# A change to a kernel

A Trainium2 kernel in raw Bass. Each change is traced through the code before it is run; then its result is given, and at the end why.

## The inputs

From the reference program:

~~~python
D_MODEL = 1024
BATCH = 1
SEQ = 256
DEPTH = 1
GRID_W = 64
CTX_LEN = 256
N_FOURIER_GROUPS = 4
FOURIER_GROUP_DIM = 128
FOURIER_WIDTH = N_FOURIER_GROUPS * FOURIER_GROUP_DIM
NA_HEADS = 8
HEAD_DIM = 64
NA_WIDTH = NA_HEADS * HEAD_DIM
IN_WIDTH = FOURIER_WIDTH + 3 * NA_WIDTH
WIN_ROWS = 8
WIN_COLS = 16
N_BRANCHES = 2
D_FF = 4 * D_MODEL
ROPE_THETA = 10000.0
NORM_EPS = 1e-6
N_MOD = 6
N_MEM = 256
ATT_HEADS = 4
ATT_WIDTH = ATT_HEADS * HEAD_DIM
CONV_WIDTH = 384
CONV_KERNEL = 31
CONV_PAD = CONV_KERNEL // 2
RWKV_HEADS = 6
RWKV_WIDTH = RWKV_HEADS * HEAD_DIM
MIX_WIDTH = ATT_WIDTH + CONV_WIDTH + RWKV_WIDTH
DECAY_RANK = 64
ICLR_RANK = 64
GATE_RANK = 128
RWKV_PROJ = 3 * RWKV_WIDTH + 2 * DECAY_RANK + 2 * ICLR_RANK + GATE_RANK
IN_PROJ = ATT_WIDTH + 2 * CONV_WIDTH + RWKV_PROJ
N_EXPERTS = 16
EXPERT_FF = 1024
CAPACITY_FACTOR = 2
LN_EPS = 1e-5
GN_EPS = 64e-5
L2_EPS = 1e-12
DECAY_SCALE = 0.606531
_drawn_inputs = setup_inputs
def setup_inputs(seed=0):
    out = dict(first_inputs(seed))
    for name, value in second_inputs(seed + 1).items():
        if name != "x":
            out[name + "_2"] = value
    return out
def setup_inputs(seed=0):
    import zlib
    import numpy as np
    out = dict(_drawn_inputs(seed))
    spreads = {}
    factors = {'norm1_g': 6.484,
     'norm2_g': 3.012,
     'q_norm_g': 8.0,
     'k_norm_g': 8.0,
     'rpb': 8.0,
     'norm_mem_g_2': 8.0,
     'conv_b_2': 8.0,
     'conv_ln_g_2': 15.42,
     'conv_ln_b_2': 64.0,
     'k_k_2': 26.538,
     'k_a_2': 2.788,
     'lnx_g_2': 19.476,
     'lnx_b_2': 64.0,
     'norm_ffn_g_2': 3.643,
     'r_k_2': 4.62}
    for name, (base, spread) in spreads.items():
        noise = np.random.default_rng([zlib.crc32(name.encode()), seed]).standard_normal(out[name].shape)
        drawn = base * np.exp(spread * noise) if base else spread * noise
        out[name] = __import__('jax').numpy.asarray(drawn.astype(out[name].dtype))
    for name, factor in factors.items():
        out[name] = (out[name] * factor).astype(out[name].dtype)
    return out
~~~

## The kernel

This version passes the check below. Parts that the changes do not touch are left out, as marked.

~~~python
from collections import deque
from contextlib import ExitStack
import numpy as np
# ... lines 4 to 9 stand in the diff
AX = mybir.AxisListType
DECAY = 0.606531
SLAB = 2048
PACK = [
    ("c2", 16), ("bada", 48), ("n1", 8), ("n2", 8), ("qg", 64), ("kg", 64), ("nmix", 8), ("nmem", 8),
    ("convw", 93), ("convb", 3), ("lng", 3), ("lnb", 3), ("smu", 24), ("dw0", 6), ("ia0", 6), ("kk", 3),
    ("ka", 3), ("rk", 3), ("nffn", 8), ("fing", 8), ("lnxg", 384), ("lnxb", 384), ("wr", 128),
    ("dup", 384), ("iup", 384), ("gup", 384),
]
CONST = [
    ("ident", 128), ("ones", 128), ("blk", 128), ("dftc", 256), ("dftn", 1024), ("cos", 128), ("sin", 128),
    ("amask", 64), ("iota", 32), ("ind2", 2),
]
LEVELS = 7
WIN2 = (5, 6, 8, 9, 4, 7, 1, 2, 3, 0)
def offsets(table):
    at, out = 0, {}
    for name, n in table:
        out[name] = (at, n)
        at += n
# ... lines 30 to 35 stand in the diff
    for s in range(4):
        order += [("gate", 2 * s), ("gate", 2 * s + 1)] + [("ada", 8 + 4 * s + q) for q in range(4)]
    order += [("fo", 0), ("fo", 1), ("ao", 0), ("ao", 1)]
    order += [("wo", s) for s in range(4)]
    order += [("mk", 0), ("mv", 0)]
    order += [("m1", s) for s in range(16)] + [("m2", s) for s in range(16)]
    order += [("win2", s) for s in WIN2]
    order += [("wo2", s) for s in range(4)]
    for e in range(17):
        if e < 16:
            order += [(n, 4 * e + 2 * kh + fh) for kh in range(2) for n in ("eg", "eu") for fh in range(2)]
        if e and e % 4 == 0:
            order += [("ed", 4 * x + 2 * kh + fh) for fh in range(2) for kh in range(2) for x in range(e - 4, e)]
    return order
class Engine:
    def __init__(self, sem):
        self.queue, self.sem, self.tick, self.passed = [], sem, 0, {}
    def wait(self, producers):
        need, left = {}, [producers]
        while left:
# ... lines 56 to 58 left out
            elif p is not None:
                left.extend(p)
        for sem, value in need.items():
            if self.passed.get(sem, 0) < value:
                self.passed[sem] = value
                self.queue.append(lambda e, s=sem, v=value: e.wait_ge(s, v))
    def run(self, fn, *producers):
        self.wait(producers)
        self.tick += 1
        self.queue.append(lambda e, f=fn, s=self.sem: f(e).then_inc(s, 1))
        return (self.sem, self.tick)
    def quiet(self, fn, *producers):
        self.wait(producers)
        self.queue.append(fn)
    def load(self, out, src, sem, value, *producers):
        self.wait(producers)
        self.queue.append(lambda e: e.dma_start(out, src).then_inc(sem, 16))
        return (sem, value)
def build(nc, xT, cT, memT, pack, bias, const, masks, w, out):
    PO, PN = offsets(PACK)
    CO, CN = offsets(CONST)
    ctx = ExitStack()
    with ctx:
        def sb(name, shape, dt=F32):
            return ctx.enter_context(nc.sbuf_tensor(name, shape, dt))
        def sem(name):
            return ctx.enter_context(nc.semaphore(name))
        NRING = 5
        AR = 144 * 256
        packt = sb("packt", [128, PN])
# ... lines 89 to 94 stand in the diff
        PE, AC, DV, PL, SP = (Engine(sem(n)) for n in ("s_pe", "s_act", "s_dve", "s_pool", "s_sp"))
        def pk(name):
            a, n = PO[name]
            return packt[:, a:a + n]
        def cn(name):
            a, n = CO[name]
            return constt[:, a:a + n]
        small_at = [0]
        def tiny(n):
            a = small_at[0]
            small_at[0] += n
            assert small_at[0] <= 820
            return small[:, a:a + n]
        def region(kb, *dims):
            n = int(np.prod(dims))
            a = int(kb * 256)
            assert a + n <= AR, (kb, dims)
            v = arena[:, a:a + n]
            names = "abcd"[:len(dims)]
            if len(dims) > 1:
# ... lines 115 to 120 stand in the diff
        def bank():
            i, readers = pool.popleft()
            return i, banks[i], readers
        def free(i, *readers):
            pool.append((i, list(readers)))
        slots = deque()
        for i in range(NRING):
            slots.append((ring[:, i * SLAB:(i + 1) * SLAB], sem(f"s_w{i}"), 0, []))
        pending = deque(slab_order())
        landed, extra = {}, []
        def refill():
            while slots and pending:
                place, s, used, readers = slots.popleft()
                name, n = pending.popleft()
                t = SP.load(place, w[name][n], s, 16 * (used + 1), readers)
                landed[(name, n)] = (place, t, s, used + 1)
        def add_slot(view, *readers):
            s = sem(f"s_x{len(extra)}")
            extra.append(s)
            slots.append((view, s, 0, list(readers)))
            return s
        def slab(name, n, k):
# ... lines 143 to 155 stand in the diff
            for j, (l, r) in enumerate(pairs):
                f = lambda e, l=l, r=r, j=j: e.matmul(dst, l, r, start=(j == 0), stop=(j == last))
                if j < last:
                    PE.quiet(f)
                else:
                    t = PE.run(f)
            return t
        def turn(dst, src, *producers):
            return PE.run(lambda e: e.transpose(dst, src, ident), *producers)
        def act(dst, src, func, *producers, bias=0.0, scale=1.0, accum=None):
            if accum is None:
                return AC.run(lambda e: e.activation(dst, src, func, bias=bias, scale=scale), *producers)
            return AC.run(lambda e: e.activation(dst, src, func, bias=bias, scale=scale, accum_out=accum),
                          *producers)
        def copy(eng, dst, src, *producers):
            if eng is AC:
                return act(dst, src, ACT.Copy, *producers)
            return eng.run(lambda e: e.tensor_copy(dst, src), *producers)
        def tt(eng, dst, a, b, op, *producers):
            return eng.run(lambda e: e.tensor_tensor(dst, a, b, op), *producers)
        def ts(eng, dst, a, s1, s2, op0, op1, *producers):
            if op1 is None:
                return eng.run(lambda e: e.tensor_scalar(dst, a, s1, None, op0), *producers)
            return eng.run(lambda e: e.tensor_scalar(dst, a, s1, s2, op0, op1), *producers)
        def stt(dst, a, s, b, op0, op1, *producers):
            return DV.run(lambda e: e.scalar_tensor_tensor(dst, a, s, b, op0, op1), *producers)
        def rsq(dst, src, scale, eps, *producers):
            a = ts(DV, dst, src, scale, eps, ALU.mult, ALU.add, *producers)
# ... lines 184 to 190 stand in the diff
        TH = region(32, 16, 256)
        BI = region(48, 64, 64)
        V = region(64, 4, 512)
        QT = region(72, 4, 256)
# ... lines 195 to 198 left out
        YF = region(96, 4, 256)
        YA = region(100, 4, 256)
        P = region(104, 3, 512)
        PT = region(110, 3, 512)
        UC = region(104, 2, 4, 256)
        CQ = region(116, 2, 64)
        SQ = region(116.5, 2, 64)
        CK = region(117, 2, 64)
# ... lines 207 to 220 stand in the diff
        a = act(c2, pk("c2"), ACT.Tanh, t_pack, scale=0.5)
        a = ts(DV, c2, c2, 0.5, 0.5, MUL, ADD, a)
        t_c2 = tt(DV, c2v[:, :, 0:2], c2.rearrange("p (k b) -> p k b", k=8),
# ... lines 224 to 230 stand in the diff
                for q in range(4):
                    f = lambda e, k=k, q=q: e.matmul(b[32 * q:32 * q + 32, :], c2v[:, 4 * kh + k, :], wv[q][0][:, k, :],
                                                     start=(kh == 0 and k == 0), stop=(kh == 1 and k == 3),
                                                     tile_position=(0, 32 * q))
                    last = PE.run(f, wv[q][1], t_c2, readers) if k == 3 or k == 0 else PE.quiet(f)
                    if k == 3:
                        done("ada", 8 * part + 4 * kh + q, last)
            return last
        def ada_end(part, i, b, last, mr_free):
            e = copy(AC, MR, b[:, :], last, mr_free)
# ... lines 241 to 247 stand in the diff
                   .to_broadcast([128, 4, 4, 2]), ADD, t)
            free(i, m)
            return t, m
# ... lines 251 to 273 stand in the diff
            a = ts(PL, gg, g, scale, 0.0, MUL, ADD, t_pack)
            o = []
            for i in range(2):
                cs = cn("cos").rearrange("p (i d) -> p i d", i=2)[:, i, :]
                sn = cn("sin").rearrange("p (i d) -> p i d", i=2)[:, i, :]
                o.append(tt(PL, dc[:, i, :], cs, gg, MUL, a, t_const))
                for x in range(2):
                    for half in range(2):
                        d, f = 32 * x + 16 * half, 32 * x + 16 * (1 - half)
                        o.append(tt(PL, ds[:, i, d:d + 16], sn[:, d:d + 16], gg[:, f:f + 16], MUL, a, t_const))
# ... lines 284 to 302 stand in the diff
            return got
        rstd = tiny(8 * 6).rearrange("p (i h) -> p i h", i=6)
        t_turned = {}
        normed = []
        def norm_rope(kind, tl, i, b, t):
# ... lines 308 to 310 left out
            bv = b[:, :].rearrange("p (h d) -> p h d", h=8)
# ... lines 312 to 315 left out
            a = DV.run(lambda e: e.tensor_reduce(r, nv, AX.X, ADD), a)
            _, a = rsq(r, r, 1.0 / 64, 1e-6, a)
            a = tt(DV, nv, bv, r.unsqueeze(2).to_broadcast([128, 8, 64]), MUL, a)
            free(i, a)
            if kind == "c":
                a = tt(PL, nv, nv, kg.unsqueeze(1).to_broadcast([128, 8, 64]), MUL, a)
            else:
                cs, sn, tabs = (CQ, SQ, t_tq) if kind == "q" else (CK, SK, t_tk)
                o = []
                for x in range(2):
                    for half in range(2):
                        d, f = 32 * x + 16 * half, 32 * x + 16 * (1 - half)
                        o.append(tt(DV, mv[:, :, d:d + 16], nv[:, :, f:f + 16],
                                    sn[:, tl, d:d + 16].unsqueeze(1).to_broadcast([128, 8, 16]), MUL, a, tabs,
                                    m_free[z % 4]))
                c = tt(PL, nv, nv, cs[:, tl, :].unsqueeze(1).to_broadcast([128, 8, 64]), MUL, o, a, tabs)
                a = tt(PL, n, n, m, ADD, c, o)
                m_free[z % 4] = a
            normed.append((kind, tl, n, a))
        def turn_rows(kind, tl, n, a):
            j, p, rd = bank()
            for c in range(4):
                t = turn(p[:, c * 128:(c + 1) * 128], n[:, c * 128:(c + 1) * 128], a, rd)
            at = tl + (2 if kind == "c" else 0)
            dst = (QT if kind == "q" else KT)[:, :, at * 128:(at + 1) * 128]
            e = copy(AC, dst, p[:, :].rearrange("p (c t) -> p c t", c=4), t)
            free(j, e)
            t_turned[(kind, tl)] = e
        got = rows((4, 5), (0, 1, 2, 3))
        gq = rows((2, 3), (0, 1))
        for tl in range(4):
            norm_rope("k" if tl < 2 else "c", tl % 2, *got[tl])
        for tl in range(2):
            norm_rope("q", tl, *gq[tl])
        got = rows((6, 7), (0, 1, 2, 3))
        t_v = []
        for tl in range(4):
            i, b, t = got[tl]
# ... lines 354 to 366 stand in the diff
            t_f.append(e)
        for z in normed:
            turn_rows(*z)
        dc = cn("dftc")
        dn = cn("dftn").rearrange("p (s m t) -> p s m t", s=2, m=2)
        t_u = []
        for m in range(2):
            for g2 in range(2):
                i, b, rd = bank()
                for j in range(2):
                    t = mm(b[:, j * 256:(j + 1) * 256], [(FT[:, 2 * g2 + j, m * 128:(m + 1) * 128], dc)],
                           t_f[g2], t_const, rd)
                e = copy(DV, UC[:, m, 2 * g2:2 * g2 + 2, :], b[:, :].rearrange("p (j t) -> p j t", j=2), t)
                free(i, e)
                t_u.append(e)
        t_yf = []
        for g2 in range(2):
            i, b, rd = bank()
            for j in range(2):
                g = 2 * g2 + j
                t = mm(b[:, j * 256:(j + 1) * 256],
                       [(UC[:, m, g, s * 128:(s + 1) * 128], dn[:, s, m, :]) for m in range(2) for s in range(2)],
                       t_u, rd)
            e = copy(DV, YF[:, 2 * g2:2 * g2 + 2, :], b[:, :].rearrange("p (j t) -> p j t", j=2), t)
            free(i, e)
            t_yf.append(e)
# ... lines 393 to 403 stand in the diff
            t_th[s] = ts(PL, TH[:, 2 * s:2 * s + 2, :], TH[:, 2 * s:2 * s + 2, :], 0.5, 0.5, MUL, ADD, e)
        late = {"free": t_mr, "mod": []}
        def ada_step(part, kh):
            if kh == 0:
                late["bank"] = bank()
            i, b, rd = late["bank"]
            last = ada(part, kh, b, rd)
            if kh:
                late["free"], m = ada_end(part, i, b, last, late["free"])
                late["mod"].append(m)
        filler = deque()
# ... lines 415 to 419 left out
        units = [(h, qt) for h in range(8) for qt in range(2)]
# ... lines 421 to 424 left out
        pt_free = [t_uc_read] * 3
        held = {}
        def att_scores(u):
            h, qt = units[u]
            c, r0 = h // 2, 64 * (h % 2)
            i, b, rd = bank()
            q = QT[r0:r0 + 64, c, qt * 128:(qt + 1) * 128]
            t = mm(b[:, :], [(q, KT[r0:r0 + 64, c, :])], list(t_turned.values()), rd)
            t = tt(DV, b[:, 0:256], b[:, 0:256], BIv[:, 2 * h + qt, :], ADD, t, t_bm)
            t = DV.run(lambda e: e.tensor_reduce(stat[:, 0, u:u + 1], b[:, :], AX.X, ALU.max, negate=True), t)
# ... lines 435 to 439 left out
        def att_turn(u):
# ... lines 441 to 445 left out
            e = copy(AC if u % 2 else DV, PT[:, u % 3, :], b[:, :], x, pt_free[u % 3])
            free(i, e)
            held[u] = (e, t2)
        def att_out(u):
            h, qt = units[u]
            e, t2 = held.pop(u)
            i, b, rd = bank()
            x = mm(b[:, 0:64],
                   [(PT[:, u % 3, j * 128:(j + 1) * 128], V[:, j, h * 64:(h + 1) * 64]) for j in range(4)],
                   e, t_v, rd)
            pt_free[u % 3] = x
            t_o[qt].append(ts(DV, O[:, qt, h * 64:(h + 1) * 64], b[:, 0:64],
                              stat[:, 2, u:u + 1], None, MUL, None, x, t2, t_u))
            free(i, t_o[qt][-1])
        for u in range(18):
            if u < 16:
                att_scores(u)
            if filler:
                filler.popleft()()
# ... lines 465 to 468 left out
        while filler:
            filler.popleft()()
        t_mod = late["mod"]
        gs2 = tiny(8)
        t_mod = t_mod + [stt(gs2, mod[:, 32:40, 0], 1.0, pk("n2"), ADD, MUL, t_mod)]
        t_ya = []
        for qt in range(2):
# ... lines 476 to 498 stand in the diff
                                     last, t_th[n], xn1)
                        free(i, part[n])
                    else:
# ... lines 502 to 518 stand in the diff
                c = 2 * s + j
                t_x1[c] = stt(X[:, c, :], b[:, j * 256:(j + 1) * 256], mod[:, 16 + c, 0:1], X[:, c, :], MUL, ADD,
# ... lines 521 to 526 stand in the diff
            t = mm(b[:, 0:256], [(ones, sq[:, k, :]) for k in range(8)], t, rd)
            fr, t = rsq(rs, b[:, 0:256], 1.0 / 1024, 1e-6, t)
            free(i, fr)
            return t
        SQ2 = region(8, 8, 256)
# ... lines 532 to 541 stand in the diff
        wv, t = slab("mk", 0, 8)
        i, b, rd = bank()
        for j in range(2):
            last = mm(b[:, j * 256:(j + 1) * 256], [(wv[:, k, j * 128:(j + 1) * 128], MEM[:, k, :]) for k in range(8)],
                      t, t_m, rd)
        done("mk", 0, last)
        t_kh = copy(AC, KH, b[:, :].rearrange("p (j t) -> p j t", j=2), last)
        free(i, t_kh)
        wv, t = slab("mv", 0, 8)
        i, b, rd = bank()
        for j in range(2):
            last = mm(b[:, j * 256:(j + 1) * 256], [(MEM[:, k, j * 128:(j + 1) * 128], wv[:, k, :]) for k in range(8)],
                      t, t_m, rd)
        done("mv", 0, last)
        t_vh = copy(AC, VH, b[:, :].rearrange("p (j t) -> p j t", j=2), last)
        free(i, t_vh)
# ... lines 558 to 588 stand in the diff
            done("m2", s, last)
            if s % 2:
                t_x1[c] = stt(X[:, c, :], b[:, 0:256], mod[:, 40 + c, 0:1], X[:, c, :], MUL, ADD, last, t_mod)
                free(i, t_x1[c])
# ... lines 593 to 599 stand in the diff
        GA = region(71, 3, 256)
        U = region(136, 3, 288)
        CA = region(139.5, 3, 256)
        CSQ = region(10, 3, 256)
        RAW = region(83.5, 4, 258)
        QH = region(88, 2, 256)
        P2 = region(90, 2, 512)
# ... lines 607 to 619 stand in the diff
        t_val = [None] * 3
# ... lines 621 to 632 stand in the diff
                bv = b[:, j * 256:(j + 1) * 256]
                if c < 2:
                    t_q2[c] = copy(AC, QH[:, c, :], bv, last)
                    o.append(t_q2[c])
                elif c < 5:
                    t_val[c - 2] = copy(AC, VAL[:, c - 2, :], bv, last, t_mlp)
                    o.append(t_val[c - 2])
                elif c < 8:
                    t_ga[c - 5] = act(GA[:, c - 5, :], bv, ACT.Tanh, last, t_mlp, scale=0.5)
                    o.append(t_ga[c - 5])
                else:
                    c -= 8
                    r = RAW[:, c % 4, :]
                    e = copy(AC, r[:, 1:257], bv, last, raw_free[c % 4])
                    x = act(PF[:, c, :], bv, ACT.Copy, last, t_c0, t_mlp, scale=c0[:, c:c + 1])
                    o += [e, x]
                    x = stt(PF[:, c, :], r[:, 0:256], smu[:, 0, c:c + 1], PF[:, c, :], MUL, ADD, e, x, zz)
# ... lines 650 to 665 stand in the diff
            for k in range(1, 31):
                for c in range(3):
                    t_cv[c] = stt(CA[:, c, :], U[:, c, k:k + 256], cw[:, c, k:k + 1], CA[:, c, :], MUL, ADD, t_cv[c])
                if k % 2 == 0:
# ... lines 670 to 674 left out
        def mem_head(h):
            c, r0 = h // 2, 64 * (h % 2)
            i, b, rd = bank()
            bv = b[:, :].rearrange("p (q m) -> p q m", q=2)
            for q in range(2):
                t = mm(bv[:, q, :], [(QH[r0:r0 + 64, c, q * 128:(q + 1) * 128], KH[r0:r0 + 64, c, :])],
                       t_q2, t_kh, rd)
            m = s2[:, 0, h, :]
            a = DV.run(lambda e: e.tensor_reduce(m, bv, AX.X, ALU.max), t)
            a = ts(DV, s2[:, 1, h, :], m, -0.125, None, MUL, None, a)
            pv = P2[:, h % 2, :].rearrange("p (q m) -> p q m", q=2)
            x = [act(pv[:, q, :], bv[:, q, :], ACT.Exp, a, pf2[h % 2], scale=0.125, bias=s2[:, 1, h, q:q + 1],
# ... lines 687 to 690 left out
            for j in range(4):
                t = turn(b[:, j * 128:(j + 1) * 128], P2[:, h % 2, j * 128:(j + 1) * 128], x, rd)
            pf2[h % 2] = t
            e = copy(AC, PT2[:, h % 2, :], b[:, :], t, ptf2[h % 2])
# ... lines 695 to 704 left out
        def mem_end():
            i, b, rd = bank()
            for q in range(2):
                for c in range(2):
                    t = turn(b[:, (c * 2 + q) * 128:(c * 2 + q + 1) * 128], O2S[:, q, c * 128:(c + 1) * 128], t_o2, rd)
            e = copy(AC, MIX[:, 0:2, :], b[:, :].rearrange("p (c t) -> p c t", c=2), t)
# ... lines 711 to 721 left out
        Y = region(106, 2, 384)
# ... lines 723 to 728 left out
        XX = [region(64 + 18 * d, 6, 2, 128) for d in range(2)]
        LN = [region(70 + 18 * d, 6, 2, 128) for d in range(2)]
        MQ = [region(76 + 18 * d, 6, 2, 128) for d in range(2)]
# ... lines 732 to 741 stand in the diff
            a = ts(DV, KK[:, c, :], PF[:, 3 + c, :], pk("kk")[:, c:c + 1], None, MUL, None, t_pf[3 + c], t_mlp)
            s = act(LW[:, c, :], KK[:, c, :], ACT.Square, a)
            i, b, rd = bank()
            t = mm(b[:, 0:256], [(cn("blk"), LW[:, c, :])], s, rd)
# ... lines 746 to 748 left out
        t_rrk = [ts(DV, RRK[:, c, :], PF[:, c, :], pk("rk")[:, c:c + 1], None, MUL, None, t_pf[c]) for c in range(3)]
        t_wd = act(PF[:, 9, :], PF[:, 9, :], ACT.Tanh, t_pf[9])
        a = act(PF[:, 11, :], PF[:, 11, :], ACT.Tanh, t_pf[11], scale=0.5)
        t_sg = ts(PL, PF[:, 11, :], PF[:, 11, :], 0.5, 0.5, MUL, ADD, a)
        t_vn = []
        for m in range(2):
            i, b, rd = bank()
            for c in range(3):
                t = turn(b[:, c * 128:(c + 1) * 128], PF[:, 6 + c, m * 128:(m + 1) * 128], t_pf[6 + c], rd)
            e = copy(AC, VN[:, m, :], b[:, 0:384], t)
# ... lines 759 to 764 left out
        def up(name, src, d, dst, bias, *producers):
            o = []
            for c in range(3):
                i, b, rd = bank()
                t = mm(b[:, 0:256], [(pk(name)[64 * d:64 * d + 64, c * 128:(c + 1) * 128], src[64 * d:64 * d + 64, :])],
                       rd, *producers[:1])
                e = act(dst[:, c, :], b[:, 0:256], ACT.Tanh, t, t_hw, *producers[1:], scale=0.5,
                        bias=bias[:, 3 * d + c:3 * d + c + 1])
# ... lines 773 to 776 left out
        for d in range(2):
# ... lines 778 to 780 left out
            sc = [DV.run(lambda e, c=c, m=m: e.tensor_tensor_scan(
# ... lines 782 to 965 left out
        i, b, rd = bank()
# ... lines 967 to 971 left out
        i, b, rd = bank()
# ... lines 973 to 983 left out
        i, b, rd = bank()
# ... lines 985 to 1000 left out
        for m in range(2):
# ... lines 1002 to 1013 left out
            _, r = rsq(rs, rs, 1.0 / 64, 64e-5, s)
# ... lines 1015 to 1031 left out
        for s in range(4):
            wv, t = slab("wo2", s, 8)
# ... lines 1034 to 1053 left out
        t_r = norm(X, t_x3, SQ2, RS4, last)
        t_h3 = [stt(H3[:, k, :], X[:, k, :], pk("nffn")[:, k:k + 1], RS4, MUL, MUL, t_r) for k in range(8)]
        wr = pk("wr").rearrange("p (k e) -> p k e", k=8)
        i, b, rd = bank()
# ... lines 1058 to 1077 left out
        i, b, rd = bank()
# ... lines 1079 to 1092 left out
        i, b, rd = bank()
# ... lines 1094 to 1121 left out
        def gate_up(e):
            i, b, rd = bank()
            for kh in range(2):
                wv = [slab(n, 4 * e + 2 * kh + fh, 4) for n in ("eg", "eu") for fh in range(2)]
# ... lines 1126 to 1137 left out
        def hidden(e, i, b, last):
# ... lines 1139 to 1145 left out
            bv = b[:, :].rearrange("p (c n) -> p c n", c=4)
# ... lines 1147 to 1152 left out
        def down(g):
            ev = []
            es_ = range(4 * g, 4 * g + 4)
            for fh in range(2):
                i, b, rd = bank()
                for kh in range(2):
                    wv = [slab("ed", 4 * e + 2 * kh + fh, 4) for e in es_]
# ... lines 1160 to 1208 left out
        t_r = norm(X, t_x4, SQ2, RS4)
        OUT = H3
        s_out = sem("s_out")
# ... lines 1212 to 1214 left out
        SP.wait([(s_out, 32)])
# ... lines 1216 to 1218 left out
        def _(e):
# ... lines 1220 to 1222 left out
        def _(e):
# ... lines 1224 to 1226 left out
        def _(e):
# ... lines 1228 to 1230 left out
        def _(e):
# ... lines 1232 to 1234 left out
        def _(e):
            for f in SP.queue:
                f(e)
def shape_constants():
# ... lines 1239 to 1247 left out
    at = np.where(d[None] < 32, (t // 64)[:, None], (t % 64)[:, None])
# ... lines 1249 to 1258 left out
    const = np.concatenate([np.asarray(o[name], np.float32).reshape(128, n) for name, n in CONST], 1)
# ... lines 1260 to 1265 left out
    masks = np.concatenate(m + up + [p[:, None] > p[None], p[:, None] >= p[None]], 1).astype(np.float32)
    return np.ascontiguousarray(const), np.ascontiguousarray(masks)
def kernel(**inputs):
# ... lines 1269 to 1281 left out
    pk = {
# ... lines 1283 to 1296 left out
    pack = np.ascontiguousarray(np.concatenate([pk[n].reshape(128, c) for n, c in PACK], 1))
# ... lines 1298 to 1300 left out
    bias = a["rpb"][0][:, dr[:, None, :, None], dc[None, :, None, :]].reshape(8, 2, 128, 256)
    bias = np.ascontiguousarray(bias.transpose(2, 0, 1, 3).reshape(128, 4096))
    const, masks = shape_constants()
    m2 = a["w_mlp2"][0].reshape(2, 16, 128, 8, 128).transpose(3, 0, 2, 1, 4).reshape(16, 128, SLAB)
# ... lines 1305 to 1327 left out
~~~

## The check

Each version is built for the chip and then run in the instruction-level simulator with its race detector on. The run must end, and the outputs must be finite and agree with the reference within bounds. A version can fail by a data race, a semaphore race, a deadlock, NaN or inf, wrong values, a read of memory that it has not written, or a refusal by the build. The simulator fills memory that was never written with NaN and refuses most reads of bytes that still belong to an earlier tile.

## Change 1, to the kernel above

~~~diff
--- before.py
+++ after.py
@@ -4,6 +4,7 @@
 import concourse.bass as bass
 from concourse import mybir
 F32 = mybir.dt.float32
+F32R = mybir.dt.float32r
 U8 = mybir.dt.uint8
 ALU = mybir.AluOpType
 ACT = mybir.ActivationFunctionType
@@ -30,6 +31,7 @@
     return out, at
 SLABS = [("ada", 24), ("win", 8), ("gate", 8), ("fo", 2), ("ao", 2), ("wo", 4), ("m1", 16), ("m2", 16),
          ("win2", 10), ("mk", 1), ("mv", 1), ("wo2", 4), ("eg", 64), ("eu", 64), ("ed", 64)]
+HALVED = ("win", "gate", "fo", "ao", "wo", "m1", "m2", "win2")
 def slab_order():
     order = [("ada", s) for s in range(8)]
     order += [("win", s) for s in (4, 5, 2, 3, 6, 7, 0, 1)]
@@ -89,6 +91,9 @@
         constt = sb("constt", [128, CN])
         maskt = sb("maskt", [128, LEVELS * 384 + 512], U8)
         small = sb("small", [128, 820])
+        with ExitStack() as names:
+            halved = [names.enter_context(nc.sbuf_tensor(f"half{i}", [128, SLAB], F32R))
+                      for i in range(NRING + AR // SLAB)]
         ring = sb("ring", [128, NRING * SLAB])
         arena = sb("arena", [128, AR])
         banks = [ctx.enter_context(nc.psum_tensor(f"bank{i}", [128, 512], F32)) for i in range(8)]
@@ -115,6 +120,8 @@
                 v = v.rearrange(f"p ({' '.join(names)}) -> p {' '.join(names)}",
                                 **{names[i]: dims[i] for i in range(len(dims))})
             return v
+        MUL, ADD, SUB = ALU.mult, ALU.add, ALU.subtract
+        ALL = slice(None)
         ident = cn("ident")
         ones = cn("ones")
         pool = deque((i, []) for i in range(8))
@@ -143,13 +150,45 @@
             refill()
             place, t, s, used = landed[(name, n)]
             return place.rearrange("p (k n) -> p k n", k=k), t
-        retired = []
         def done(name, n, reader):
             place, t, s, used = landed.pop((name, n))
-            if retired and s is retired[0]:
-                return
+            if (name, n) in halves:
+                hi_free.append((halves[(name, n)][0], [reader]))
+            for v, x in once:
+                if s is x:
+                    hi_free.append((v, [reader]))
+                    return
             slots.append((place, s, used, [reader]))
             refill()
+        hi_free, halves = deque(), {}
+        once = [(v, add_slot(v)) for v in (region(120, SLAB), region(128, SLAB))]
+        to_cut = deque(x for x in slab_order() if x[0] in HALVED)
+        def half(v):
+            width = NRING * SLAB if v.name == "ring" else AR
+            row, at = divmod(v.offset, width)
+            assert v.ap[0][0] == width
+            return bass.AP(halved[at // SLAB + (0 if v.name == "ring" else NRING)], row * SLAB + at % SLAB,
+                           [(SLAB, v.ap[0][1])] + list(v.ap[1:]))
+        def halve(hi, v, *producers):
+            a = act(half(hi), v, ACT.Copy, *producers)
+            return [a, tt(DV, half(v), v, half(hi).bitcast(F32), SUB, a)]
+        def cut():
+            x = to_cut.popleft()
+            v, readers = hi_free.popleft()
+            place, t, _, _ = landed[x]
+            halves[x] = (v, halve(v, place, t, readers))
+        def slab2(name, n, k):
+            refill()
+            if (name, n) not in halves:
+                cut()
+            while hi_free and to_cut and to_cut[0] in landed:
+                cut()
+            hi, t = halves[(name, n)]
+            return [half(v.rearrange("p (k n) -> p k n", k=k)) for v in (hi, landed[(name, n)][0])], t
+        def three(pairs):
+            return [x for (ah, al), (bh, bl) in pairs for x in ((ah, bh), (ah, bl), (al, bh))]
+        def both(hi_lo, *at):
+            return [v[at] for v in hi_lo]
         def mm(dst, pairs, *producers):
             PE.wait(producers)
             last = len(pairs) - 1
@@ -184,7 +223,6 @@
             b = act(dst, dst, ACT.Sqrt, a)
             c = DV.run(lambda e: e.reciprocal(dst, dst), b)
             return a, c
-        MUL, ADD, SUB = ALU.mult, ALU.add, ALU.subtract
         X = region(0, 8, 256)
         C = region(8, 8, 256)
         HX = region(16, 8, 512)
@@ -207,14 +245,15 @@
         SK = region(117.5, 2, 64)
         RS = region(118, 512)
         SQR = region(32, 8, 512)
-        t_pack = AC.load(packt[:, :], pack, sem("s_pack"), 16)
+        n0 = PO["nmix"][0]
+        t_pack = AC.load(packt[:, 0:n0], pack[:, 0:n0], sem("s_pack"), 16)
         t_x = AC.load(X, xT, sem("s_x"), 16)
+        t_id = AC.load(constt[:, 0:256], const[:, 0:256], sem("s_id"), 16)
         t_c = AC.load(C, cT, sem("s_c"), 16)
-        t_const = AC.load(constt[:, :], const, sem("s_const"), 16)
-        MF = region(120, LEVELS * 384 + 512)
-        t_mask = AC.load(MF, masks, sem("s_mask"), 16)
         refill()
-        cwide = region(134.5, 256)
+        t_const = [t_id, (sem("s_const"), 16)]
+        t_pack2 = (sem("s_pack2"), 16)
+        cwide = region(100, 256)
         c2v = cwide.rearrange("p (k m) -> p k m", k=8)
         t_c2 = PL.run(lambda e: e.memset(cwide, 0.0))
         c2 = tiny(16)
@@ -224,7 +263,7 @@
                   pk("c2").rearrange("p (k b) -> p k b", k=8), MUL, a, t_c2)
         mod = tiny(96).rearrange("p (m b) -> p m b", m=48)
         bada = pk("bada")
-        MR = region(132.5, 512)
+        MR = region(118, 512)
         def ada(part, kh, b, readers):
             wv = [slab("ada", 8 * part + 4 * kh + q, 4) for q in range(4)]
             for k in range(4):
@@ -241,7 +280,7 @@
             free(i, e)
             i, b, rd = bank()
             for j in range(4):
-                t = turn(b[:, j * 128:(j + 1) * 128], MR[:, j * 128:(j + 1) * 128], e, rd, t_const)
+                t = turn(b[:, j * 128:(j + 1) * 128], MR[:, j * 128:(j + 1) * 128], e, rd, t_id)
             m = tt(DV, mod[:, 16 * part:16 * part + 16, :].rearrange("p (q j) b -> p q j b", q=4),
                    b[:, :].rearrange("p (j q m) -> p q j m", j=4, q=4)[:, :, :, 0:2],
                    bada[:, 16 * part:16 * part + 16].rearrange("p (q j) -> p q j", q=4).unsqueeze(3)
@@ -251,23 +290,28 @@
         sa = act(SQR[:, :, 0:256], X, ACT.Square, t_x)
         sc = act(SQR[:, :, 256:512], C, ACT.Square, t_c)
         bi, b, rd = bank()
-        t = mm(b[:, :], [(ones, SQR[:, k, :]) for k in range(8)], sa, sc, t_const, rd)
+        t = mm(b[:, :], [(ones, SQR[:, k, :]) for k in range(8)], sa, sc, t_id, rd)
         fr, t_rs = rsq(RS, b[:, :], 1.0 / 1024, 1e-6, t)
         free(bi, fr)
-        t_bias = AC.load(region(48, 4096), bias, sem("s_bias"), 16)
         xn0 = tt(DV, HX[:, :, 0:256], X, RS[:, 0:256].unsqueeze(1).to_broadcast([128, 8, 256]), MUL, t_rs, t_x)
         xn1 = tt(DV, HX[:, :, 256:512], C, RS[:, 256:512].unsqueeze(1).to_broadcast([128, 8, 256]), MUL, t_rs, t_c)
         ai, ab, ard = bank()
         ada(0, 0, ab, ard)
-        t_mr, t = ada_end(0, ai, ab, ada(0, 1, ab, ard), None)
+        SP.load(constt[:, 256:CN], const[:, 256:CN], *t_const[1])
+        t_mr, t = ada_end(0, ai, ab, ada(0, 1, ab, ard), [xn0, xn1])
         gs1 = tiny(16).rearrange("p (m b) -> p m b", m=8)
         t = stt(gs1, mod[:, 8:16, :], 1.0, pk("n1").unsqueeze(2).to_broadcast([128, 8, 2]), ADD, MUL, t)
         t_h = [None] * 8
+        HXH = [C, region(136, 8, 256)]
+        def hx(k, t0, t1):
+            h = t0 // 256
+            return half(HXH[h][:, k, t0 - 256 * h:t1 - 256 * h]), half(HX[:, k, t0:t1])
         for k in range(8):
             u = ts(DV, HX[:, k, 0:256], HX[:, k, 0:256], gs1[:, k, 0:1], mod[:, k, 0:1], MUL, ADD, t, xn0)
             v = act(HX[:, k, 256:512], HX[:, k, 256:512], ACT.Identity, t, xn1,
                     scale=gs1[:, k, 1:2], bias=mod[:, k, 1:2])
-            t_h[k] = [u, v]
+            t_h[k] = [
+                halve(HXH[0][:, k, :], HX[:, k, 0:256], u, xn1), halve(HXH[1][:, k, :], HX[:, k, 256:512], v)]
         qg, kg = pk("qg"), pk("kg")
         def tables(g, dc, ds, scale):
             gg = tiny(64)
@@ -284,19 +328,18 @@
             return o
         t_tq = tables(qg, CQ, SQ, 0.125)
         t_tk = tables(kg, CK, SK, 1.0)
-        t_mask = PL.run(lambda e: e.tensor_copy(maskt[:, :], MF), t_mask)
-        lent = add_slot(arena[:, 120 * 256:128 * 256], t_mask)
+        t_bias = SP.load(region(48, 4096), bias, sem("s_bias"), 16)
         t_bm = tt(PL, BI, BI, cn("amask").unsqueeze(1).to_broadcast([128, 64, 64]), ADD, t_bias, t_const)
         QNR = region(32, 6, 512)
         m_free = [None] * 4
         def rows(names, tiles):
             got = [bank() for _ in tiles]
             for h, n in enumerate(names):
-                wv, t = slab("win", n, 8)
+                wv, t = slab2("win", n, 8)
                 for ti, tl in enumerate(tiles):
                     i, b, rd = got[ti]
                     last = mm(b[:, h * 256:(h + 1) * 256],
-                              [(HX[:, k, tl * 128:(tl + 1) * 128], wv[:, k, :]) for k in range(8)],
+                              three((hx(k, tl * 128, (tl + 1) * 128), both(wv, ALL, k)) for k in range(8)),
                               t, t_h, rd)
                     got[ti] = (i, b, last)
                 done("win", n, last)
@@ -354,13 +397,15 @@
             e = copy(AC, V[:, tl, :], b[:, :], t)
             free(i, e)
             t_v.append(e)
+        hi_free.append((region(136, SLAB), [t]))
         t_f = []
         for n in range(2):
-            wv, t = slab("win", n, 8)
+            wv, t = slab2("win", n, 8)
             i, b, rd = bank()
             for j in range(2):
                 last = mm(b[:, j * 256:(j + 1) * 256],
-                          [(wv[:, k, j * 128:(j + 1) * 128], HX[:, k, 0:256]) for k in range(8)], t, t_h, rd)
+                          three((both(wv, ALL, k, slice(j * 128, (j + 1) * 128)), hx(k, 0, 256)) for k in range(8)),
+                          t, t_h, rd)
             done("win", n, last)
             e = copy(AC, FT[:, 2 * n:2 * n + 2, :], b[:, :].rearrange("p (j t) -> p j t", j=2), last)
             free(i, e)
@@ -393,11 +438,12 @@
         t_uc_read = t
         t_th = [None] * 8
         def gate_step(s):
-            wv, t = slab("gate", s, 8)
+            wv, t = slab2("gate", s, 8)
             i, b, rd = bank()
             for j in range(2):
                 last = mm(b[:, j * 256:(j + 1) * 256],
-                          [(wv[:, k, j * 128:(j + 1) * 128], HX[:, k, 0:256]) for k in range(8)], t, t_h, rd)
+                          three((both(wv, ALL, k, slice(j * 128, (j + 1) * 128)), hx(k, 0, 256)) for k in range(8)),
+                          t, t_h, rd)
             done("gate", s, last)
             e = act(TH[:, 2 * s:2 * s + 2, :], b[:, :].rearrange("p (j t) -> p j t", j=2), ACT.Tanh, last, scale=0.5)
             free(i, e)
@@ -476,23 +522,28 @@
             i, b, rd = bank()
             for c in range(4):
                 t = turn(b[:, c * 128:(c + 1) * 128], O[:, qt, c * 128:(c + 1) * 128], t_o[qt], rd)
-            e = copy(AC, YA[:, :, qt * 128:(qt + 1) * 128], b[:, :].rearrange("p (c t) -> p c t", c=4), t)
+            e = copy(AC, YA[:, :, qt * 128:(qt + 1) * 128], b[:, :].rearrange("p (c t) -> p c t", c=4), t,
+                     t_mod)
             free(i, e)
             t_ya.append(e)
+        YFH, YAH = region(112, 4, 256), region(92, 4, 256)
+        t_yf = [t_yf, halve(YFH, YF, t_yf, pt_free, t)]
+        t_ya = [t_ya, halve(YAH, YA, t_ya)]
         MG = C
         M2 = region(84, 4, 512)
+        MGH = region(104, 8, 256)
         t_mg = [None] * 4
         part = {}
-        for name, Y, ty, g0 in (("fo", YF, t_yf, 0), ("ao", YA, t_ya, 8)):
+        for name, Y, ty, g0 in (("fo", (YFH, YF), t_yf, 0), ("ao", (YAH, YA), t_ya, 8)):
             for s in range(2):
-                wv, t = slab(name, s, 4)
+                wv, t = slab2(name, s, 4)
                 for c2_ in range(2):
                     n = 2 * s + c2_
                     i, b, rd = bank()
                     for j in range(2):
                         col = (2 * c2_ + j) * 128
-                        last = mm(b[:, j * 256:(j + 1) * 256], [(wv[:, k, col:col + 128], Y[:, k, :]) for k in range(4)],
-                                  t, ty, rd)
+                        last = mm(b[:, j * 256:(j + 1) * 256], three((both(wv, ALL, k, slice(col, col + 128)), [half(v[:, k, :]) for v in Y])
+                                        for k in range(4)), t, ty, rd)
                     bv = b[:, :].rearrange("p (j t) -> p j t", j=2)
                     if name == "fo":
                         part[n] = tt(DV, MG[:, 2 * n:2 * n + 2, :], bv, TH[:, 2 * n:2 * n + 2, :], MUL,
@@ -502,17 +553,20 @@
                         m = M2[:, n, :].rearrange("p (j t) -> p j t", j=2)
                         e = tt(DV, m, bv, TH[:, 8 + 2 * n:10 + 2 * n, :], MUL, last, t_th[4 + n], m_free)
                         free(i, e)
-                        t_mg[n] = tt(PL, MG[:, 2 * n:2 * n + 2, :], MG[:, 2 * n:2 * n + 2, :], m, ADD, e, part[n])
+                        g = MG[:, 2 * n:2 * n + 2, :]
+                        e = tt(DV, g, g, m, ADD, e, part[n])
+                        t_mg[n] = halve(MGH[:, 2 * n:2 * n + 2, :], g, e)
                 done(name, s, last)
         MEM = region(24, 8, 256)
         t_mem = SP.load(MEM, memT, sem("s_mem"), 16, last)
         t_x1 = [None] * 8
         for s in range(4):
-            wv, t = slab("wo", s, 8)
+            wv, t = slab2("wo", s, 8)
             i, b, rd = bank()
             for j in range(2):
                 last = mm(b[:, j * 256:(j + 1) * 256],
-                          [(wv[:, k, j * 128:(j + 1) * 128], MG[:, k, :]) for k in range(8)], t, t_mg, rd)
+                          three((both(wv, ALL, k, slice(j * 128, (j + 1) * 128)), (half(MGH[:, k, :]), half(MG[:, k, :])))
+                                for k in range(8)), t, t_mg, rd)
             done("wo", s, last)
             o = []
             for j in range(2):
@@ -521,6 +575,10 @@
                               last, t_mod)
                 o.append(t_x1[c])
             free(i, *o)
+        SP.load(packt[:, n0:PN], pack[:, n0:PN], *t_pack2)
+        MF = region(104, LEVELS * 384 + 512)
+        t_mask = SP.load(MF, masks, sem("s_mask"), 16, last)
+        t_mask = PL.run(lambda e: e.tensor_copy(maskt[:, :], MF), t_mask)
         def norm(src, producers, sq, rs, *sq_free):
             t = [act(sq[:, k, :], src[:, k, :], ACT.Square, producers[k], *sq_free) for k in range(8)]
             i, b, rd = bank()
@@ -532,10 +590,11 @@
         RS2 = region(118, 256)
         RS3 = region(119, 256)
         H = region(16, 8, 256)
+        HH = SQ2
         t_rm = norm(MEM, [t_mem] * 8, SQ2, RS3, last)
         t_m = []
         for k in range(8):
-            t_m.append(stt(MEM[:, k, :], MEM[:, k, :], pk("nmem")[:, k:k + 1], RS3, MUL, MUL, t_rm))
+            t_m.append(stt(MEM[:, k, :], MEM[:, k, :], pk("nmem")[:, k:k + 1], RS3, MUL, MUL, t_rm, t_pack2))
         t_r2 = norm(X, t_x1, SQ2, RS2, t_rm)
         KH = region(64, 2, 256)
         VH = region(66, 2, 256)
@@ -558,31 +617,36 @@
         t_h2 = []
         for k in range(8):
             a = tt(DV, H[:, k, :], X[:, k, :], RS2, MUL, t_r2, t_x1[k])
-            t_h2.append(ts(DV, H[:, k, :], H[:, k, :], gs2[:, k:k + 1], mod[:, 24 + k, 0:1], MUL, ADD, a, t_mod))
+            a = ts(DV, H[:, k, :], H[:, k, :], gs2[:, k:k + 1], mod[:, 24 + k, 0:1], MUL, ADD, a, t_mod)
+            t_h2.append(halve(HH[:, k, :], H[:, k, :], a, t_r2))
         A = region(32, 32, 256)
+        AH = region(68, 32, 256)
         t_a = [None] * 16
         for s in range(16):
-            wv, t = slab("m1", s, 8)
+            wv, t = slab2("m1", s, 8)
             i, b, rd = bank()
             for j in range(2):
                 last = mm(b[:, j * 256:(j + 1) * 256],
-                          [(wv[:, k, j * 128:(j + 1) * 128], H[:, k, :]) for k in range(8)], t, t_h2, rd)
+                          three((both(wv, ALL, k, slice(j * 128, (j + 1) * 128)), (half(HH[:, k, :]), half(H[:, k, :])))
+                                for k in range(8)), t, t_h2, rd)
             done("m1", s, last)
             av = A[:, 2 * s:2 * s + 2, :]
             bv = b[:, :].rearrange("p (j t) -> p j t", j=2)
             e = act(av, bv, ACT.Relu, last)
-            t_a[s] = tt(DV, av, av, bv, MUL, e)
-            free(i, t_a[s])
+            e = tt(DV, av, av, bv, MUL, e)
+            free(i, e)
+            t_a[s] = halve(AH[:, 2 * s:2 * s + 2, :], av, e)
         for s in range(16):
-            wv, t = slab("m2", s, 16)
+            wv, t = slab2("m2", s, 16)
             if s % 2 == 0:
                 i, b, rd = bank()
             c = s // 2
             PE.wait([t, rd] + t_a)
-            for k in range(16):
-                f = lambda e, k=k, b=b, wv=wv, s=s: e.matmul(b[:, 0:256], wv[:, k, :], A[:, 16 * (s % 2) + k, :],
-                                                             start=(s % 2 == 0 and k == 0), stop=(s % 2 == 1 and k == 15))
-                if k < 15:
+            pairs = three((both(wv, ALL, k), [half(v[:, 16 * (s % 2) + k, :]) for v in (AH, A)]) for k in range(16))
+            for k, (x, y) in enumerate(pairs):
+                f = lambda e, k=k, b=b, x=x, y=y, s=s: e.matmul(b[:, 0:256], x, y, start=(s % 2 == 0 and k == 0),
+                                                                stop=(s % 2 == 1 and k == 47))
+                if k < 47:
                     PE.quiet(f)
                 else:
                     last = PE.run(f)
@@ -593,7 +657,8 @@
         t_x2 = t_x1
         t_mlp = last
         t_r = norm(X, t_x2, SQ2, RS2)
-        t_h = [stt(H[:, k, :], X[:, k, :], pk("nmix")[:, k:k + 1], RS2, MUL, MUL, t_r) for k in range(8)]
+        t_h = [halve(HH[:, k, :], H[:, k, :], stt(H[:, k, :], X[:, k, :], pk("nmix")[:, k:k + 1], RS2, MUL, MUL, t_r),
+                     t_r) for k in range(8)]
         MIX = region(8, 8, 256)
         PF = region(24, 12, 256)
         VAL = region(68, 3, 256)
@@ -607,13 +672,11 @@
         PT2 = region(94, 2, 512)
         CM = region(142.5, 256)
         CR = region(33, 256)
-        zz = [PL.run(lambda e: e.memset(U[:, :, 0:15], 0.0), t_mlp),
-              PL.run(lambda e: e.memset(U[:, :, 271:288], 0.0), t_mlp),
-              PL.run(lambda e: e.memset(RAW[:, :, 0:1], 0.0), t_mlp),
+        zz = [PL.run(lambda e: e.memset(RAW[:, :, 0:1], 0.0), t_mlp),
               PL.run(lambda e: e.memset(RAW[:, :, 257:258], 0.0), t_mlp)]
         smu = pk("smu").rearrange("p (a c) -> p a c", a=2)
         c0 = tiny(12)
-        a = tt(PL, c0, smu[:, 0, :], smu[:, 1, :], ADD, t_pack)
+        a = tt(PL, c0, smu[:, 0, :], smu[:, 1, :], ADD, t_pack2)
         t_c0 = ts(PL, c0, c0, -1.0, 1.0, MUL, ADD, a)
         raw_free = [None] * 4
         t_pf = [None] * 12
@@ -621,12 +684,13 @@
         t_ga = [None] * 3
         t_q2 = [None] * 2
         def in_step(s):
-            wv, t = slab("win2", s, 8)
+            wv, t = slab2("win2", s, 8)
             i, b, rd = bank()
             o = []
             for j in range(2):
                 last = mm(b[:, j * 256:(j + 1) * 256],
-                          [(wv[:, k, j * 128:(j + 1) * 128], H[:, k, :]) for k in range(8)], t, t_h, rd)
+                          three((both(wv, ALL, k, slice(j * 128, (j + 1) * 128)), (half(HH[:, k, :]), half(H[:, k, :])))
+                                for k in range(8)), t, t_h, rd)
             done("win2", s, last)
             for j in range(2):
                 c = 2 * s + j
@@ -650,16 +714,17 @@
                     t_pf[c] = stt(PF[:, c, :], r[:, 2:258], smu[:, 1, c:c + 1], PF[:, c, :], MUL, ADD, x)
                     raw_free[c % 4] = t_pf[c]
             free(i, *o)
-        retired.append(lent)
         for s in WIN2:
             in_step(s)
+        zz += [PL.run(lambda e: e.memset(U[:, :, 0:15], 0.0), t_pf),
+               PL.run(lambda e: e.memset(U[:, :, 271:288], 0.0), t_q2, t_val, t_ga)]
         cw = pk("convw").rearrange("p (c k) -> p c k", c=3)
         t_cv = [None] * 3
         t_u3 = []
         def conv_start():
             for c in range(3):
                 a = ts(DV, GA[:, c, :], GA[:, c, :], 0.5, 0.5, MUL, ADD, t_ga[c])
-                a = tt(DV, U[:, c, 15:271], VAL[:, c, :], GA[:, c, :], MUL, a, t_val[c])
+                a = tt(DV, U[:, c, 15:271], VAL[:, c, :], GA[:, c, :], MUL, a, t_val[c], zz)
                 t_u3.append(a)
                 t_cv[c] = ts(DV, CA[:, c, :], U[:, c, 0:256], cw[:, c, 0:1], pk("convb")[:, c:c + 1], MUL, ADD, a, zz)
         def conv_taps():
@@ -732,10 +797,10 @@
         def tiles(v):
             return v.rearrange("p c (i t) -> p (c i) t", i=2)
         hw = tiny(12)
-        t_hw = [ts(PL, hw[:, 0:6], pk("dw0"), 0.5, 0.0, MUL, ADD, t_pack),
-                ts(PL, hw[:, 6:12], pk("ia0"), 0.5, 0.0, MUL, ADD, t_pack)]
+        t_hw = [ts(PL, hw[:, 0:6], pk("dw0"), 0.5, 0.0, MUL, ADD, t_pack2),
+                ts(PL, hw[:, 6:12], pk("ia0"), 0.5, 0.0, MUL, ADD, t_pack2)]
         omka = tiny(3)
-        t_ka = ts(PL, omka, pk("ka"), -1.0, 1.0, MUL, ADD, t_pack)
+        t_ka = ts(PL, omka, pk("ka"), -1.0, 1.0, MUL, ADD, t_pack2)
         t_kk = []
         RSK = [X1[:, c, :] for c in range(3)]
         for c in range(3):
~~~

### Trace

1. Hunks, in order.
 - F32R and `HALVED` are added. 23 `half{i}` tensors of [128, 2048] are allocated and released before `ring` and `arena`.
 - MUL/ADD/SUB move up and `ALL` is added.
 - `done` changes, and `hi_free`, `halves`, `once`, `half`, `halve`, `cut`, `slab2` and `three` appear. Regions 120 and 128 become one-time slots.
 - The pack and const loads are split (`s_pack2`, `s_id`, `s_const`). cwide moves to 100 and MR to 118.
 - HX gets high halves in C (8..16) and 136..144. The bias load moves to SP.
 - Matmuls for win, gate, fo, ao, wo, m1, m2 and win2 take three products. New high buffers are YFH 112, YAH 92, MGH 104, HH 8 and AH 68.
 - Masks load into 104 after `wo`. The two U memsets move after the WIN2 loop with new waits, and `retired` goes away.

2. Do the aliases line up? 5 + 36864/2048 = 23 halves of 8192 bytes make 188416 bytes. Ring plus arena is (10240 + 36864)·4 = 188416 bytes. Each half starts where the matching 2048 columns of ring or arena start, if the released space is reused from the same base. Each `half(v)` must stay in one 2048-column block, since dim 0 steps one row.
 - Regions 8, 16, 104, 112, 120, 128 and 136 are block-aligned; YFH takes the first 1024 columns of its block.
 - YA starts at 25600 = 12·2048+1024 and is 1024 long, ending at the block end.
 - YAH starts at 23552 = 11·2048+1024, likewise.
 - AH slices start at 17408+512s and are 512 long, so none crosses a block.
 HX slices are at most 256 long and stay inside a 512 row. This closes.

3. Are the operands legal and the values right? `halve` writes hi by an ACT Copy to F32R and lo by a DVE subtract to F32R, waiting on `a`. Both matmul operands are F32R, and output is fp32 in a bank. Only lo·lo is dropped, which is small. The m2 count is 16·3 = 48 pairs with stop at k == 47. The numbers close; the Trainium skill does not say how the build tests F32R producers.

4. The early slots. `slots` holds r0..r4, 120, 128, so ada 0..6 land there and ada 7 follows into r0. `done("ada", 5)` and `done("ada", 6)` match `once` and append 120 and 128 to `hi_free`, each with its PE reader. The first `slab2("win", 4, 8)` therefore has two entries. No pop from an empty deque occurs.

5. cwide at 100: the last ada matmuls read it during the filler. YA (100..104) is written with the added `t_mod`, which follows those matmuls. MR at 118..120 overlays RS; `ada_end` gets `[xn0, xn1]`, the readers of RS. Both close.

6. C as HXH[0]: `halve(HXH[0][:, k, :], ..., u, xn1)` waits for the last read of C. MG = C is written on DVE after `last` of a `fo` matmul. The TensorE page says matmuls complete in program order, so the gate reads are done. HXH[1] at 136 enters `hi_free` with `[t]`, the last matmul of the final V tile; the later win and gate steps use only columns 0..255, in HXH[0]. Closed.

7. Split loads. `t_id` covers constt 0:256, which is ident and ones. DFT matmuls wait `t_const`, now a list of both. For packt beyond nmix, the MEM stt on DVE waits `t_pack2`, so later DVE reads are ordered; Pool reads wait `t_pack2` too. The `up` matmuls follow t_wd, which follows DVE's t_pf. MF (104..116.5) loads after `last` of `wo`, the last reader of MGH. The SP bias load sits behind refills whose readers were already traced, so no cycle forms.

8. MLP buffers. The first `halve(HH...)` waits t_r2, after the PE reads of SQ2. AH (68..100) is read until t_mlp; RAW memsets wait t_mlp, and so do VAL and GA writes. These close.

9. The rotation of the high buffers must now be followed to the U memsets. `hi_free` is FIFO, and frees happen in slab order. Win indices 0..7 alternate 120 and 128 (index 6 takes 120, index 7 takes 128). Region 136 is appended after `done("win", 7)` and goes to index 8. From index 6 on, the index mod 3 gives 0 → 120, 1 → 128, 2 → 136.
 Indices before win2: 8+8+2+2+4+16+16 = 56. So WIN2 position j has index 56+j.
 - j=0 (slab 5): 56 mod 3 = 2 → 136.
 - j=3 (slab 9): 59 → 136.
 - j=6 (slab 1): 62 → 136.
 - j=9 (slab 0): 65 → 136.

10. Which slabs does t_pf cover? In `in_step`, c = 2s+j and PF entries come from s = 4..9. WIN2 is (5, 6, 8, 9, 4, 7, 1, 2, 3, 0), so the last t_pf comes at j=5 (slab 7). Slabs 1, 2, 3 and 0 yield only t_val, t_ga and t_q2.

11. The moved memset: `PL.run(lambda e: e.memset(U[:, :, 0:15], 0.0), t_pf)`. U is `region(136, 3, 288)`, so it writes columns 0..14, 288..302 and 576..590 of the 136 block. Slab 1's high half lies there, and its matmuls read k=0 columns 0..255, k=1 and k=2. Is the memset ordered after these reads? Pool waits only for DVE ticks up to slab 7's stt. Slab 1's matmuls come after slab 7's on PE and nothing makes them finish first; t_val is not among this memset's producers.

12. Could some other wait on Pool cover it? The Pool instructions before are the RAW memsets (t_mlp) and c0 (t_pack2). `in_step` puts nothing on Pool. The second memset, columns 271:288, waits t_q2, t_val and t_ga and so is safe, but it follows the first on Pool and cannot hold it back.

13. Is the reverse order guaranteed? The high half of slab 1 may be made before t_pf, but its PE reads are not awaited. Slab 0's half is then written by ACT into the same block at position 9, also unordered with the memset. A Pool write and a PE read, and a Pool write and an ACT write, therefore share bytes with no order. Zeros may also land in weights that are about to be used.

14. Remaining places. `conv_start` waits `zz`, whose second entry follows the last win2 matmul, so CA (139.5..142.5) and the U data are safe. CSQ at 10 overlays HH, but its data comes from CA; its writer is left out. Later users of 120..136 are also left out, and nothing is claimed of them.

15. Weighing: alias layout, slot counts, split loads and the three products hold. The fault is the first U memset, which waits t_pf while region 136 still serves as the high half of slabs 1 and 0. The missing order is there on every schedule, so the race detector is expected to report it before outputs are compared. A lesser risk is a build refusal over the released F32R tensors, which no printed line supports.

Verdict before the run: it fails with a data race (chance of passing: 9 in 100).

### Result

The version failed with a data race.

~~~text
RaceCondition: Single-core race (core 0)
WRITE(arena) without proper synchronization with prior op READ(half22) which is PE instruction #3542, but this WRITE is only synchronized with PE instructions through #3540.
Prior Instruction I-3797 :  PE Matmult out=[dt.float32@bank4_set:[[512, 128], [1, 256]]] in=[dt.float32r@half7_set:[[2048, 128], [1, 256]], dt.float32r@half22_set:[[2048, 128], [1, 128]]] start_tensor_calc=False stop_tensor_calc=False tile_size=(128, 128) tile_position=(0, 0) 
Current Instruction I-8983 :  PL Memset wait:S[s_dve]>=361 out=[dt.float32@arena_set+34816:[[36864, 128], [288, 3], [1, 15]]] mode=Const constant=0  update:S[s_pool]++1
~~~

## Trying a fix

Step 11 found this fault. `half22` is block 17, columns from 34816, region 136. PE #3540 closes slab 7; #3542 is slab 1's second product. The Pool memset waits only for `t_pf`. It also needs `t_q2`, `t_val` and `t_ga`, as its neighbour does.

~~~diff
--- before.py
+++ after.py
@@ -717,5 +717,5 @@
         for s in WIN2:
             in_step(s)
-        zz += [PL.run(lambda e: e.memset(U[:, :, 0:15], 0.0), t_pf),
+        zz += [PL.run(lambda e: e.memset(U[:, :, 0:15], 0.0), t_pf, t_q2, t_val, t_ga),
                PL.run(lambda e: e.memset(U[:, :, 271:288], 0.0), t_q2, t_val, t_ga)]
         cw = pk("convw").rearrange("p (c k) -> p c k", c=3)
~~~

Slab 0 is last in `WIN2`, and `t_q2` follows its final matmul, which itself waited for both instructions of `halve`. Every use of region 136 as a high half thus precedes both U memsets. No cycle arises: the second memset already waits for the same lists, and `in_step` uses only the earlier RAW entries of `zz`. The remaining risk is a fault in left-out later users of the arena, or values outside the bounds. Chance of passing: 82 in 100.

The patched version passed the check.

The pass confirms that waiting for `t_q2` cures the race. The try says the memset "also needs `t_q2`, `t_val` and `t_ga`", but `t_q2` alone suffices: its ACT copies follow the `t_val` and `t_ga` writes. The kept `t_pf` adds no order: the DVE subtract of slab 0's `halve` comes after it on DVE, and slab 0's matmuls wait for that subtract. No other place to mend shows; the patched version was not run on a chip.

## Why change 1 failed

A write must be ordered after every earlier reader and writer of its bytes, and across engines that takes a wait. PE completes matmuls in order, as the TensorE page states, so one result after the last reader is enough. Before the change no weights lay at 136 ahead of the U memsets, and `t_mlp` sufficed. After it, 136 holds the high halves of slabs 1 and 0, while the last result in `t_pf` belongs to slab 7, which comes before both. On a chip, zeros could enter live weights, or slab 0's high half could overwrite the zero padding (not run).

The trace in hindsight. The forecast was right, and steps 9 to 11 decided it. Step 14 has one slip: `zz` starts with the two RAW memsets, so the entry that follows the last win2 matmul is the fourth, not the second; its conclusion stands, because `conv_start` waits for all of `zz`. Step 13 named the unordered ACT write of slab 0's half but not that it could leave weights in the padding; the patched version orders that write as well. Position 9 there is slab 0's place in `WIN2`; the write itself is queued earlier, when `slab2` is called for slab 2 at position 7, because slab 1 has freed region 136 by then. The doubts in steps 2 and 3 about reused space and F32R operands are settled for the build and simulator, since the patched version passed. Step 14 left `CSQ`'s writer and later users of 120..136 open on left-out lines; that pass settles them for the check only.

To carry over. When a rotating weight buffer is laid over a later tensor, work out which slab uses it last and check that the first write to each part of the tensor, padding memsets included, is ordered after the last matmul of that slab and not only after a result of an earlier one.
